# Modulated block: bidirectional gated-memory attention, window pooling, squared-ReLU feed-forward

A Trainium2 kernel in Tile, and a series of changes to it. Each change is traced through the code, then its result is given.

The kernel splits each fp32 operand of its large products into a rounded high part and a remainder, and accumulates three matmuls per term in PSUM. It first builds the normalised input tiles `Hh` and `Hl`, the value rows and the gate columns, then runs four pooling windows while the `gates` generator is advanced between blocks. For each head, `scan(h)` walks 16 chunks through stages `s0` to `s3`, and every second yield advances a `fill` generator that projects queries and keys for the next head or, during the last head, runs `o_proj` for all four heads. Backward states go into `Cb` tiles (17 slots), forward states into `Cf`, and both use one `kv` PSUM slot. DRAM tiles carry results between phases, and the order of accesses to tiles, with the slot counts of each tag, orders the engines.

## The inputs

The reference program's inputs, by name, type and shape:

~~~text
x: float32 [1, 2048, 1024]
c: float32 [1, 1024]
w_ada: float32 [1, 1024, 6144]
b_ada: float32 [1, 6144]
g_mix: float32 [1, 1024]
w_in: float32 [1, 1024, 2576]
b_igate: float32 [1, 2, 4]
b_fgate: float32 [1, 2, 4]
g_head: float32 [1, 512]
w_pool: float32 [1, 4, 128, 128]
pool_scale: float32 [1, 512]
w_out: float32 [1, 1024, 1024]
g_ffn: float32 [1, 1024]
w_ff1: float32 [1, 1024, 4096]
w_ff2: float32 [1, 4096, 1024]
g_final: float32 [1024]
~~~

## The kernel

This version passes the check below.

~~~python
from contextlib import ExitStack
import concourse.bass as bass
import concourse.tile as tile
from concourse import mybir
from concourse.masks import make_identity
from concourse._compat import with_exitstack
F32 = mybir.dt.float32
F32R = mybir.dt.float32r
BF16 = mybir.dt.bfloat16
AF = mybir.ActivationFunctionType
ALU = mybir.AluOpType
PSUM = bass.MemoryType.PSUM
DRAM = bass.MemoryType.DRAM
P = 128
D = 1024
T = 2048
KT = D // P
NT = T // P
NB = T // 512
H = 4
DFF = 4096
NF = DFF // P
EPS = 1e-6
WIN = (2, 4, 8, 16)
NEG = -1.0e30
FILL_NUM, FILL_DEN = 1, 2
VG = 272
@with_exitstack
def block_kernel(ctx, tc, x, x_t, cb, w_ada, b_ada, g_mix, g_ffn, g_head, p_scale, w_col, w_vg,
                 w_v2, w_o, w_1, w_2, w_pool, b_gate, edge, g_fin, out):
    nc = tc.nc
    ve, sc, gp, pe, dma = nc.vector, nc.scalar, nc.gpsimd, nc.tensor, nc.sync.dma_start
    def asf(ap):
        return ap.bitcast(F32)
    const = ctx.enter_context(tc.tile_pool(name="const", bufs=1))
    big = ctx.enter_context(tc.tile_pool(name="big", bufs=8))
    wp = ctx.enter_context(tc.tile_pool(name="wp", bufs=2))
    dram = ctx.enter_context(tc.tile_pool(name="dram", bufs=1, space=DRAM))
    psA = ctx.enter_context(tc.tile_pool(name="psA", bufs=2, space=PSUM))
    def raw(name, n=D):
        t = wp.tile([P, D], F32, tag="raw", name=name, bufs=3)
        return t[:, :n]
    def evt(name):
        return wp.tile([P, 516], F32, tag="ev", name=name, bufs=3)
    def mm(name):
        return psA.tile([P, 512], F32, tag="mm", name=name)
    def tp(name):
        return psA.tile([P, 512], F32, tag="tp", name=name)
    ident = const.tile([P, P], F32, name="ident")
    make_identity(nc, ident)
    ones = const.tile([P, P], F32, name="ones")
    gp.memset(ones, 1.0)
    mhalf = const.tile([P, 4], F32, name="mhalf")
    gp.memset(mhalf, -0.5)
    def small(name, src, n):
        t = const.tile([P, n], F32, name=name)
        dma(t, src)
        return t
    c_bc = wp.tile([P, D], F32, tag="bc", name="c_bc", bufs=1)
    c_row = raw("c_row")[0:1]
    dma(c_row, cb)
    bada = small("bada", b_ada, 48)
    gmix = small("gmix", g_mix, KT)
    mod = const.tile([P, 48], F32, name="mod")
    s1 = const.tile([P, KT], F32, name="s1")
    s2 = const.tile([P, KT], F32, name="s2")
    G2 = const.tile([P, 2, P], F32, name="G2")
    rstd2 = const.tile([P, NT], F32, name="rstd2")
    def late_consts():
        return (small("gffn", g_ffn, KT), small("ghead", g_head, H), small("pscale", p_scale, 4),
                small("bgate", b_gate, 2))
    qT_d = [[dram.tile([P, 512], F32, name=f"qTd{h}_{b}") for b in range(NB)] for h in range(H)]
    kT_d = [[dram.tile([P, 512], F32, name=f"kTd{h}_{b}") for b in range(NB)] for h in range(H)]
    kw_d = [[dram.tile([P, 4, P], F32, name=f"kwd{h}_{b}") for b in range(NB)] for h in range(H)]
    v_d = [dram.tile([H, P, 4, 129], F32, name=f"vd{b}") for b in range(NB)]
    o_d = [dram.tile([P, H, 512], F32, name=f"od{b}") for b in range(NB)]
    hm_d = [dram.tile([P, H, 512], F32, name=f"hmd{b}") for b in range(NB)]
    yb_d = [dram.tile([P, 4, 512], F32, name=f"ybd{b}") for b in range(NB)]
    u_d = dram.tile([P, P], F32, name="ud")
    a_d = dram.tile([P, P], F32, name="ad")
    mod_d = dram.tile([48, P], F32, name="modd")
    wo_d = [dram.tile([P, D], F32, name=f"wod{g}") for g in range(4)]
    x1_d = [dram.tile([P, D], F32, name=f"x1d{i}") for i in range(NT)]
    def mod_col(j, w=None):
        if w is None:
            w = raw(f"ada{j}")
        dma(w, w_ada[j])
        ve.scalar_tensor_tensor(w, w, 1.0, c_bc, ALU.mult, ALU.mult, accum_out=mod[:, j:j + 1])
        ve.tensor_tensor(mod[:, j:j + 1], mod[:, j:j + 1], bada[:, j:j + 1], ALU.add)
    def rstd_of(dst, ss, n, name):
        m = dst.shape[1]
        gp.tensor_scalar(dst, ss, 1.0 / n, EPS, ALU.mult, ALU.add)
        gp.tensor_tensor(dst, dst, mhalf[:, :m], ALU.pow)
    Hh, Hl = [None] * NB, [None] * NB
    with tc.tile_pool(name="pv", bufs=1) as pv, tc.tile_pool(name="psV", bufs=2, space=PSUM) as psV:
        sgc = pv.tile([P, D], F32, tag="xt", name="sgc", bufs=4)
        for n in range(2):
            q = slice(512 * n, 512 * n + 512)
            ps = tp(f"c{n}")
            pe.matmul(ps, ones[0:1, :], c_row[:, q], start=True, stop=True)
            sc.activation(sgc[:, q], ps, AF.Sigmoid)
            ve.tensor_tensor(c_bc[:, q], ps, sgc[:, q], ALU.mult)
        def stats(i, t):
            ss = rstd2[:, i:i + 1]
            junk = evt(f"jk{i}").bitcast(BF16)
            sc.activation(junk[:, :D], t, AF.Square, accum_out=ss)
            rstd_of(ss, ss, D, f"r{i}")
            return ss
        def h_tiles(b):
            Hh[b] = big.tile([P, KT, 512], F32R, tag="big", name=f"Hh{b}")
            Hl[b] = big.tile([P, KT, 512], F32R, tag="big", name=f"Hl{b}")
        def first_block():
            ts = []
            for i in range(4):
                t = pv.tile([P, D], F32, tag="xt", name=f"xt{i}", bufs=4)
                dma(t, x[i * P:(i + 1) * P, :])
                ts.append(t)
            for i in range(4):
                ve.tensor_scalar(ts[i], ts[i], stats(i, ts[i]), None, ALU.mult)
            h_tiles(0)
            return ts
        def later_block(b):
            dg = evt(f"dg{b}")[:, :512].rearrange("p (j n) -> p j n", j=4)
            for j in range(4):
                i = 4 * b + j
                t = raw(f"xs{i}")
                dma(t, x[i * P:(i + 1) * P, :])
                ve.tensor_scalar(dg[:, j], ident, stats(i, t), None, ALU.mult)
            h_tiles(b)
            xk = []
            for q in range(4):
                t = pv.tile([P, 2, 512], F32, tag="xt", name=f"xk{b}_{q}", bufs=4)
                dma(t, x_t[b, 2 * q:2 * q + 2].rearrange("a p n -> p a n"))
                xk += [t[:, 0], t[:, 1]]
            return dg, xk
        def rms_rows(b, dg):
            ps = tp(f"rb{b}")
            for j in range(4):
                pe.matmul(ps[:, j * P:(j + 1) * P], ones, dg[:, j], start=True, stop=True)
            return ps
        def split_k(b, k, src):
            hf = pv.tile([P, 512], F32, tag="hf", name=f"hf{b}_{k}", bufs=2)
            sc.activation(hf, src, AF.Identity, bias=mod[:, k:k + 1], scale=s1[:, k:k + 1])
            sc.copy(Hh[b][:, k, :], hf)
            ve.tensor_tensor(Hl[b][:, k, :], hf, asf(Hh[b][:, k, :]), ALU.subtract)
        def norm_first(ts, k):
            ps = tp(f"xT{k}")
            for j in range(4):
                pe.transpose(ps[:, j * P:(j + 1) * P], ts[j][:, k * P:(k + 1) * P], ident)
            split_k(0, k, ps)
        def norm_later(b, rb, xk, k):
            ve.tensor_tensor(xk[k], xk[k], rb, ALU.mult)
            split_k(b, k, xk[k])
        vgh, vgl, v2h, v2l = [], [], [], []
        def vg_weights():
            for p2 in range(KT // 2):
                r = raw(f"vg{p2}", 2 * VG).rearrange("p (a n) -> p a n", a=2)
                dma(r, w_vg[:, 2 * p2:2 * p2 + 2, :])
                hh = pv.tile([P, 2, VG], F32R, name=f"vgh{p2}")
                hl = pv.tile([P, 2, VG], F32R, name=f"vgl{p2}")
                sc.copy(hh, r)
                ve.tensor_tensor(hl, r, asf(hh), ALU.subtract)
                vgh.extend((hh[:, 0], hh[:, 1]))
                vgl.extend((hl[:, 0], hl[:, 1]))
            for p4 in range(KT // 4):
                r = raw(f"v2{p4}").rearrange("p (a n) -> p a n", a=4)
                dma(r, w_v2[:, 4 * p4:4 * p4 + 4, :])
                hh = wp.tile([P, 4, 256], F32R, tag="whi", name=f"v2h{p4}")
                hl = wp.tile([P, 4, 256], F32R, tag="wlo", name=f"v2l{p4}")
                sc.copy(hh, r)
                gp.tensor_tensor(hl, r, asf(hh), ALU.subtract)
                v2h.extend(hh[:, a] for a in range(4))
                v2l.extend(hl[:, a] for a in range(4))
        vacc = {}
        def vg_mm(i, k):
            b, j = divmod(i, 4)
            if k == 0 and i == 2:
                vacc[i] = (mm(f"vgp{i}"), mm(f"v2p{i}"))
            elif k == 0 and i == 3:
                vacc[i] = (tp(f"vgp{i}"), psV.tile([P, 512], F32, tag="v2", name=f"v2p{i}"))
            elif k == 0:
                vacc[i] = (psV.tile([P, 512], F32, tag="vg", name=f"vgp{i}"),
                           psV.tile([P, 512], F32, tag="v2", name=f"v2p{i}"))
            pa, pb = vacc[i]
            hh, hl = Hh[b][:, k, j * P:(j + 1) * P], Hl[b][:, k, j * P:(j + 1) * P]
            st, en = k == 0, k == KT - 1
            pe.matmul(pa[:, :VG], hh, vgh[k], start=st, stop=False)
            pe.matmul(pb[:, :256], hh, v2h[k], start=st, stop=False)
            pe.matmul(pa[:, :VG], hh, vgl[k], start=False, stop=False)
            pe.matmul(pb[:, :256], hh, v2l[k], start=False, stop=False)
            pe.matmul(pa[:, :VG], hl, vgh[k], start=False, stop=en)
            pe.matmul(pb[:, :256], hl, v2h[k], start=False, stop=en)
        def vg_out(i):
            b, j = divmod(i, 4)
            pa, pb = vacc.pop(i)
            g = G2.rearrange("p w (d h c) -> p d w h c", d=2, h=H)[:, :, :, :, i]
            ve.tensor_copy(g, pa[:, 0:16].rearrange("p (d w h) -> p d w h", d=2, w=2))
            vt = evt(f"vt{i}").rearrange("p (h e) -> p h e", h=H)
            sc.copy(vt[:, 0:2, 0:P], pa[:, 16:VG].rearrange("p (h e) -> p h e", h=2))
            ve.tensor_copy(vt[:, 2:4, 0:P], pb[:, 0:256].rearrange("p (h e) -> p h e", h=2))
            gp.memset(vt[:, :, P:P + 1], 1.0)
            dma(v_d[b][:, :, j, :].rearrange("h p e -> p h e"), vt)
        for k in range(KT):
            if k % 2 == 0:
                ada = big.tile([P, 4, D], F32, tag="big", name=f"ada_{k}")
            mod_col(8 + k, ada[:, 2 * (k % 2)])
            mod_col(k, ada[:, 2 * (k % 2) + 1])
            if k == 0:
                ts = first_block()
            if k == 1:
                vg_weights()
                gffn, ghead, pscale, bgate = late_consts()
            ve.scalar_tensor_tensor(s1[:, k:k + 1], mod[:, 8 + k:9 + k], 1.0, gmix[:, k:k + 1],
                                    ALU.add, ALU.mult)
            norm_first(ts, k)
        for b in range(NB):
            if b + 1 < NB:
                dg, xk = later_block(b + 1)
            for j in range(4):
                for k in range(KT):
                    vg_mm(4 * b + j, k)
                    if j == 0 and k == 5 and b + 1 < NB:
                        rb = rms_rows(b + 1, dg)
                        for q in range(KT):
                            norm_later(b + 1, rb, xk, q)
                vg_out(4 * b + j)
    gstack = ExitStack()
    gc = gstack.enter_context(tc.tile_pool(name="gc", bufs=1))
    vcol = gc.tile([P, P], F32, name="vcol")
    wkcol = gc.tile([P, P], F32, name="wkcol")
    emcol = gc.tile([P, P], F32, name="emcol")
    decb = gc.tile([P, P], F32, name="decb")
    def gate_rows(pg):
        def gt(name, n=P):
            return pg.tile([P, n], F32, name=name)
        li, lf, b_, m_, t0 = gt("g_li"), gt("g_lf"), gt("g_b"), gt("g_m"), gt("g_t")
        ps = tp("gT")
        pe.transpose(ps[:, 0:P], G2[:, 0], ident)
        pe.transpose(ps[:, P:2 * P], G2[:, 1], ident)
        ve.tensor_scalar(li, ps[:, 0:P], bgate[:, 0:1], None, ALU.add)
        ve.tensor_scalar(lf, ps[:, P:2 * P], bgate[:, 1:2], None, ALU.add)
        sc.activation(t0, lf, AF.Abs)
        sc.activation(t0, t0, AF.Exp, scale=-1.0)
        sc.activation(t0, t0, AF.Ln, bias=1.0)
        ve.scalar_tensor_tensor(lf, lf, 0.0, t0, ALU.min, ALU.subtract)
        fw, bw = slice(0, 64), slice(64, 128)
        ve.tensor_tensor_scan(b_[fw], ones[fw], lf[fw], 0.0, ALU.mult, ALU.add)
        ve.tensor_tensor_scan(b_[bw, ::-1], ones[bw], lf[bw, ::-1], 0.0, ALU.mult, ALU.add)
        ve.tensor_tensor_scan(m_[fw], lf[fw], li[fw], NEG, ALU.add, ALU.max)
        ve.tensor_tensor_scan(m_[bw, ::-1], lf[bw, ::-1], li[bw, ::-1], NEG, ALU.add, ALU.max)
        lasts = gt("g_last", 2)
        ve.tensor_copy(lasts[fw, 0:1], b_[fw, P - 1:P])
        ve.tensor_copy(lasts[bw, 0:1], b_[bw, 0:1])
        ve.tensor_copy(lasts[fw, 1:2], m_[fw, P - 1:P])
        ve.tensor_copy(lasts[bw, 1:2], m_[bw, 0:1])
        yield
        ps = tp("gL")
        pe.transpose(ps[0:1, 0:P], lasts[:, 0:1], ident)
        pe.transpose(ps[0:1, P:2 * P], lasts[:, 1:2], ident)
        rows = pg.tile([1, 4, P], F32, name="g_rows")
        ve.tensor_copy(rows[:, 0:2, :], ps[0:1, 0:2 * P].rearrange("p (a n) -> p a n", a=2))
        gp.memset(rows[:, 3, :], 0.0)
        for h in range(H):
            r = slice(h * NT, (h + 1) * NT)
            ve.tensor_tensor_scan(rows[:, 2, r], rows[:, 0, r], rows[:, 1, r], 0.0, ALU.add, ALU.max)
            r = slice(64 + h * NT, 64 + (h + 1) * NT)
            ve.tensor_tensor_scan(rows[:, 2, r][:, ::-1], rows[:, 0, r][:, ::-1],
                                  rows[:, 1, r][:, ::-1], 0.0, ALU.add, ALU.max)
        r2 = rows[:, 2, :].rearrange("p (d h c) -> p d h c", d=2, h=H)
        r3 = rows[:, 3, :].rearrange("p (d h c) -> p d h c", d=2, h=H)
        ve.tensor_copy(r3[:, 0, :, 1:NT], r2[:, 0, :, 0:NT - 1])
        ve.tensor_copy(r3[:, 1, :, 0:NT - 1], r2[:, 1, :, 1:NT])
        yield
        ps = tp("gM")
        pe.transpose(ps[:, 0:1], rows[:, 3, :], ident[0:1, 0:1])
        mp = gt("g_mp", 1)
        ve.tensor_copy(mp, ps[:, 0:1])
        ve.scalar_tensor_tensor(m_, b_, mp, m_, ALU.add, ALU.max)
        u = lf
        v = li
        ve.tensor_tensor(v, li, b_, ALU.subtract)
        ve.tensor_tensor(u, b_, m_, ALU.subtract)
        dma(u_d, u)
        ul = gt("g_ul", 1)
        ve.tensor_copy(ul[fw], u[fw, P - 1:P])
        ve.tensor_copy(ul[bw], u[bw, 0:1])
        a = t0
        sc.activation(a, u, AF.Exp, bias=mp)
        dma(a_d, a)
        wk = b_
        sc.activation(wk, v, AF.Exp, bias=ul)
        sc.activation(m_, m_, AF.Exp, scale=-1.0)
        ve.tensor_copy(ul[fw], a[fw, P - 1:P])
        ve.tensor_copy(ul[bw], a[bw, 0:1])
        dg = lf
        yield
        ps = tp("gC")
        pe.transpose(ps[:, 0:P], v, ident)
        pe.transpose(ps[:, P:2 * P], wk, ident)
        pe.transpose(ps[:, 2 * P:3 * P], m_, ident)
        ve.tensor_copy(vcol, ps[:, 0:P])
        ve.tensor_copy(wkcol, ps[:, P:2 * P])
        ve.tensor_copy(emcol, ps[:, 2 * P:3 * P])
        dd = gt("g_dd")
        ve.tensor_scalar(dd, ident, ul, None, ALU.mult)
        yield
        ps = tp("gD")
        pe.matmul(ps[:, 0:P], ones, dd, start=True, stop=True)
        ve.tensor_copy(decb, ps[:, 0:P])
    def col_weights(ci):
        r = raw(f"wr{ci}").rearrange("p (k n) -> p k n", k=KT)
        dma(r, w_col[ci])
        hh = wp.tile([P, KT, P], F32R, tag="whi", name=f"wh{ci}")
        hl = wp.tile([P, KT, P], F32R, tag="wlo", name=f"wl{ci}")
        sc.copy(hh, r)
        ve.tensor_tensor(hl, r, asf(hh), ALU.subtract)
        return hh, hl
    def col_mm(ci, b, w):
        hh, hl = w
        ps = mm(f"c{ci}_{b}")
        for k in range(KT):
            pe.matmul(ps, hh[:, k], Hh[b][:, k], start=k == 0, stop=False)
            pe.matmul(ps, hh[:, k], Hl[b][:, k], start=False, stop=False)
            pe.matmul(ps, hl[:, k], Hh[b][:, k], start=False, stop=k == KT - 1)
            if k in (2, 5, 7):
                yield
        return ps
    def drain(g):
        while True:
            try:
                next(g)
            except StopIteration as e:
                return e.value
    W0 = {}
    def wk0():
        W0["k"] = col_weights(4)
    def mod_row(j0):
        return mod_d[j0:j0 + KT, :].rearrange("(o a) n -> o (a n)", o=1).broadcast_to([P, D])
    with tc.tile_pool(name="pu", bufs=2) as pu, tc.tile_pool(name="psU", bufs=2, space=PSUM) as psU:
        wpl = pu.tile([P, 4, P], F32, name="wpl", bufs=1)
        dma(wpl, w_pool)
        edgec = pu.tile([P, 64], F32, name="edgec", bufs=1)
        dma(edgec, edge)
        pgs = ExitStack()
        pg = pgs.enter_context(tc.tile_pool(name="pg", bufs=1))
        gates = gate_rows(pg)
        w = col_weights(12)
        for g in range(4):
            win = WIN[g]
            hw = win // 2
            u = pu.tile([P, T + 16], F32, tag="u", name=f"u{g}")
            gp.memset(u[:, 0:8], 0.0)
            gp.memset(u[:, T + 8:T + 16], 0.0)
            for b in range(NB):
                cg = col_mm(12 + g, b, w)
                while True:
                    try:
                        next(cg)
                    except StopIteration as e:
                        ps = e.value
                        break
                if b or g:
                    next(gates, None)
                sc.copy(u[:, 8 + 512 * b:8 + 512 * b + 512], ps)
            w = col_weights(13 + g) if g < 3 else wk0()
            s = pu.tile([P, T + 16], F32, tag="s", name=f"s{g}", bufs=1)
            n = T + 15
            ve.tensor_tensor(s[:, 0:n], u[:, 0:n], u[:, 1:n + 1], ALU.add)
            d = 2
            while d < win:
                n -= d
                ve.tensor_tensor(s[:, 0:n], s[:, 0:n], s[:, d:n + d], ALU.add)
                d *= 2
            s = s[:, 8 - hw:8 - hw + T]
            ve.tensor_tensor(s[:, 0:8], s[:, 0:8], edgec[:, 16 * g:16 * g + 8], ALU.mult)
            ve.tensor_tensor(s[:, T - 8:T], s[:, T - 8:T], edgec[:, 16 * g + 8:16 * g + 16], ALU.mult)
            ve.scalar_tensor_tensor(s, s, 1.0 / win, u[:, 8:8 + T], ALU.mult, ALU.subtract)
            for b in range(NB):
                dma(yb_d[b][:, g, :], s[:, 512 * b:512 * b + 512])
            wr = raw(f"wor{g}")
            dma(wr, w_o[4 + g])
            ve.tensor_scalar(wr, wr, pscale[:, g:g + 1], None, ALU.mult)
            for n in range(2):
                ps = psU.tile([P, 512], F32, tag="y", name=f"wof{g}_{n}")
                pe.matmul(ps, wpl[:, g], wr[:, 512 * n:512 * n + 512], start=True, stop=True)
                e = evt(f"woe{g}_{n}")[:, :512]
                sc.copy(e, ps)
                dma(wo_d[g][:, 512 * n:512 * n + 512], e)
            for j in range(8 * g, 8 * g + 8):
                mod_col(16 + j)
        pgs.close()
        for k in range(KT):
            ve.scalar_tensor_tensor(s2[:, k:k + 1], mod[:, 32 + k:33 + k], 1.0, gffn[:, k:k + 1],
                                    ALU.add, ALU.mult)
    with tc.tile_pool(name="ps_", bufs=2) as sp, tc.tile_pool(name="psS", bufs=1, space=PSUM) as psS:
        def qk_proj(h, C):
            def k_post(b, ps):
                vt = sp.tile([P, 4, 129], F32, tag="va", name=f"va{h}_{b}", bufs=2)
                dma(vt, v_d[b][h])
                e = evt(f"k{h}_{b}")[:, :512]
                sc.copy(e, ps)
                dma(kT_d[h][b], e)
                yield
                pt = tp(f"kn{h}_{b}")
                for j in range(4):
                    pe.transpose(pt[:, j * P:(j + 1) * P], e[:, j * P:(j + 1) * P], ident)
                pt = pt.rearrange("p (c e) -> p c e", c=4)
                r0 = h * NT + 4 * b
                kf = evt(f"kf{h}_{b}")[:, :512].rearrange("p (c e) -> p c e", c=4)
                kb = sp.tile([P, 4, P], F32, tag="kb", name=f"kb{h}_{b}", bufs=1)
                r1 = r0 + 64
                ve.tensor_tensor(kb, pt, wkcol[:, r1:r1 + 4].unsqueeze(2).broadcast_to([P, 4, P]), ALU.mult)
                ve.tensor_tensor(kf, pt, wkcol[:, r0:r0 + 4].unsqueeze(2).broadcast_to([P, 4, P]), ALU.mult)
                dma(kw_d[h][b], kf)
                yield
                for j0 in (3, 1):
                    kv = psS.tile([P, 2, 256], F32, tag="kv", name=f"kvb{h}_{4 * b + j0}")
                    for j in (j0, j0 - 1):
                        c = 4 * b + j
                        if c == 0:
                            break
                        kvj = kv[:, j0 - j, 0:129]
                        pe.matmul(kvj, kb[:, j], vt[:, j], start=True, stop=True)
                        Cn = sp.tile([P, 129], F32, tag="Cb", name=f"Cb{h}_{c}", bufs=17)
                        if c == NT - 1:
                            ve.tensor_copy(Cn, kvj)
                        else:
                            ve.scalar_tensor_tensor(Cn, C[c], decb[:, r1 + j:r1 + j + 1], kvj,
                                                    ALU.mult, ALU.add)
                        C[c - 1] = Cn
                    yield
            def q_post(b, ps):
                e = evt(f"q{h}_{b}")[:, :512]
                sc.mul(e, ps, float(P) ** -0.5)
                dma(qT_d[h][b], e)
            p = iter(())
            if h == 0:
                wk_, wq_ = W0.pop("k"), col_weights(0)
            else:
                wq_, wk_ = col_weights(h), col_weights(4 + h)
            for n in range(2 * NB):
                is_k = (n < NB) == (h == 0)
                b = NB - 1 - n % NB if is_k else n % NB
                g = col_mm(4 + h if is_k else h, b, wk_ if is_k else wq_)
                while True:
                    try:
                        next(g)
                    except StopIteration as e:
                        ps = e.value
                        break
                    next(p, None)
                    yield
                for _ in p:
                    pass
                if is_k:
                    p = k_post(b, ps)
                    next(p)
                else:
                    q_post(b, ps)
            for _ in p:
                yield
        def scan(h, Cb):
            X = {}
            def s0(c):
                b, j = divmod(c, 4)
                if c % 2 == 0:
                    sl = slice(j * P, (j + 2) * P)
                    q2 = sp.tile([P, 2, P], F32, tag="q2", name=f"q2{h}_{c}")
                    dma(q2.rearrange("p a n -> p (a n)"), qT_d[h][b][:, sl])
                    k2 = sp.tile([P, 2, P], F32, tag="k2", name=f"k2{h}_{c}")
                    dma(k2.rearrange("p a n -> p (a n)"), kT_d[h][b][:, sl])
                    w2 = sp.tile([P, 2, P], F32, tag="w2", name=f"w2{h}_{c}")
                    dma(w2, kw_d[h][b][:, j:j + 2, :])
                    v2 = sp.tile([P, 2, 129], F32, tag="v2", name=f"v2{h}_{c}")
                    dma(v2, v_d[b][h, :, j:j + 2, :])
                    for a in range(2):
                        X[c + a] = dict(q=q2[:, a], k=k2[:, a], w=w2[:, a], v=v2[:, a])
                W = sp.tile([P, 2, P], F32, tag="W", name=f"W{h}_{c}", bufs=4)
                A = sp.tile([P, 2, P], F32, tag="A", name=f"A{h}_{c}", bufs=4)
                r0 = h * NT + c
                dma(W, u_d.rearrange("(d r) n -> r d n", d=2)[r0:r0 + 1].broadcast_to([P, 2, P]))
                dma(A, a_d.rearrange("(d r) n -> r d n", d=2)[r0:r0 + 1].broadcast_to([P, 2, P]))
                X[c].update(W=W, A=A)
            def s1(c):
                x_ = X[c]
                W, A = x_["W"], x_["A"]
                r0 = h * NT + c
                gp.affine_select(W[:, 0], W[:, 0], pattern=[[1, P]], compare_op=ALU.is_ge, fill=NEG,
                                 base=0, channel_multiplier=-1)
                gp.affine_select(W[:, 1], W[:, 1], pattern=[[-1, P]], compare_op=ALU.is_ge, fill=NEG,
                                 base=0, channel_multiplier=1)
                sc.activation(W[:, 0], W[:, 0], AF.Exp, bias=vcol[:, r0:r0 + 1])
                sc.activation(W[:, 1], W[:, 1], AF.Exp, bias=vcol[:, 64 + r0:65 + r0])
                S = psS.tile([P, 512], F32, tag="S", name=f"S{h}_{c}")
                pe.matmul(S[:, 0:P], x_["k"], x_["q"], start=True, stop=True)
                ve.tensor_tensor(W, W, S[:, 0:P].unsqueeze(1).broadcast_to([P, 2, P]), ALU.mult)
                ve.tensor_tensor(A, A, x_["q"].unsqueeze(1).broadcast_to([P, 2, P]), ALU.mult)
            def s2(c):
                x_ = X[c]
                W, A, v = x_["W"], x_["A"], x_["v"]
                a = c % 2
                r0 = h * NT + c
                num = psS.tile([P, 2, 256], F32, tag="num", name=f"n{h}_{c}", bufs=2)
                Cf = X.get("C")
                pe.matmul(num[:, 0, 0:129], W[:, 0], v, start=True, stop=c == 0)
                if c > 0:
                    pe.matmul(num[:, 0, 0:129], A[:, 0], Cf, start=False, stop=True)
                pe.matmul(num[:, 1, 0:129], W[:, 1], v, start=True, stop=c == NT - 1)
                if c < NT - 1:
                    pe.matmul(num[:, 1, 0:129], A[:, 1], Cb[c], start=False, stop=True)
                    kv = psS.tile([P, 2, 256], F32, tag="kv", name=f"kvf{h}_{c}")[:, 0, 0:129]
                    pe.matmul(kv, x_["w"], v, start=True, stop=True)
                    Cn = sp.tile([P, 129], F32, tag="Cf", name=f"Cf{h}_{c}")
                    if c == 0:
                        ve.tensor_copy(Cn, kv)
                    else:
                        ve.scalar_tensor_tensor(Cn, Cf, decb[:, r0:r0 + 1], kv, ALU.mult, ALU.add)
                    X["C"] = Cn
                den = sp.tile([P, 2], F32, tag="den", name=f"den{h}_{c}")
                em = emcol.rearrange("p (d r) -> p d r", d=2)[:, :, r0:r0 + 1]
                ve.tensor_tensor(den.unsqueeze(2), num[:, :, P:P + 1], em, ALU.max)
                ve.scalar_tensor_tensor(den.unsqueeze(2), num[:, :, P:P + 1], -1.0, den.unsqueeze(2),
                                        ALU.mult, ALU.max)
                ve.reciprocal(den, den)
                if a == 0:
                    X["hm"] = sp.tile([P, 2, P], F32, tag="hm", name=f"hm{h}_{c}", bufs=2)
                    X["ss"] = sp.tile([P, 2], F32, tag="ss", name=f"hss{h}_{c}")
                hm, ss = X["hm"], X["ss"]
                ve.tensor_scalar(hm[:, a], num[:, 0, 0:P], den[:, 0:1], None, ALU.mult)
                ve.scalar_tensor_tensor(hm[:, a], num[:, 1, 0:P], den[:, 1:2], hm[:, a], ALU.mult, ALU.add)
                jk = sp.tile([P, P], BF16, tag="jk", name=f"jk{h}_{c}", bufs=1)
                sc.activation(jk, hm[:, a], AF.Square, accum_out=ss[:, a:a + 1])
                if a == 1:
                    rstd_of(ss, ss, P, f"hr{h}_{c}")
                    ve.tensor_tensor(hm, hm, ss.unsqueeze(2).broadcast_to([P, 2, P]), ALU.mult)
                    X[c]["hm"] = hm
            def s3(c):
                b, j = divmod(c, 4)
                hm = X[c]["hm"]
                pt = tp(f"hT{h}_{c}")
                pe.transpose(pt[:, 0:P], hm[:, 0], ident)
                pe.transpose(pt[:, P:2 * P], hm[:, 1], ident)
                if j == 1:
                    X["e"] = sp.tile([P, 512], F32, tag="hme", name=f"hme{h}_{b}", bufs=1)
                e = X["e"]
                sc.mul(e[:, (j - 1) * P:(j + 1) * P], pt[:, 0:2 * P], ghead[:, h:h + 1])
                if j == 3:
                    dma(hm_d[b][:, h, :], e)
            s0(0)
            s0(1)
            yield
            s1(0)
            for c in range(NT + 2):
                if c + 2 < NT:
                    s0(c + 2)
                if c + 1 < NT:
                    s1(c + 1)
                yield
                if c < NT:
                    s2(c)
                yield
                if 2 <= c and c % 2 == 1:
                    s3(c - 2)
                yield
        def o_proj(h):
            w = col_weights(8 + h)
            for b in range(NB):
                ps = yield from col_mm(8 + h, b, w)
                e = evt(f"o{h}_{b}")[:, :512]
                sc.copy(e, ps)
                dma(o_d[b][:, h, :], e)
        def chain(*gs):
            for g in gs:
                yield from g
        Cb = [None] * NT
        for _ in qk_proj(0, Cb):
            pass
        for h in range(H):
            Cn = [None] * NT
            if h + 1 < H:
                fill = qk_proj(h + 1, Cn)
            else:
                fill = chain(*(o_proj(i) for i in range(H)))
            n = 0
            for _ in scan(h, Cb):
                n += 1
                if n % FILL_DEN < FILL_NUM:
                    next(fill, None)
            if h + 1 == H:
                mt = tp("modT")
                pe.transpose(mt[0:48, 0:P], mod, ident)
                me = evt("modTe")
                sc.copy(me[0:48, 0:P], mt[0:48, 0:P])
                dma(mod_d, me[0:48, 0:P])
                gt1 = wp.tile([P, D], F32, tag="bc", name="gt1", bufs=1)
                dma(gt1, mod_row(16))
            for _ in fill:
                pass
            Cb = Cn
    gstack.close()
    def tile_T(src, i, dst_h, dst_l, j, pool):
        for q in range(2):
            pt = tp(f"h2T{i}_{q}")
            for r in range(4):
                k = 4 * q + r
                pe.transpose(pt[:, r * P:(r + 1) * P], src[:, k * P:(k + 1) * P], ident)
            hf = evt(f"h2f{i}_{q}")[:, :512]
            for r in range(4):
                k = 4 * q + r
                sc.activation(hf[:, r * P:(r + 1) * P], pt[:, r * P:(r + 1) * P], AF.Identity,
                              bias=mod[:, 24 + k:25 + k], scale=s2[:, k:k + 1])
            f3 = hf.rearrange("p (r n) -> p r n", r=4)
            hh = dst_h[:, 4 * q:4 * q + 4, j * P:(j + 1) * P]
            ve.tensor_copy(hh, f3)
            ve.tensor_tensor(dst_l[:, 4 * q:4 * q + 4, j * P:(j + 1) * P], f3, asf(hh), ALU.subtract)
    H2 = {}
    def h2_tiles(b):
        H2[b] = (big.tile([P, KT, 512], F32R, tag="big", name=f"H2h{b}"),
                 big.tile([P, KT, 512], F32R, tag="big", name=f"H2l{b}"))
    with tc.tile_pool(name="po", bufs=2) as po, tc.tile_pool(name="psO", bufs=4, space=PSUM) as psO:
        woh, wol = {}, {}
        for q in (1, 0):
            hh = big.tile([P, 4, D], F32R, tag="big", name=f"woh{q}")
            hl = big.tile([P, 4, D], F32R, tag="big", name=f"wol{q}")
            for r in range(4):
                w = raw(f"wo{q}_{r}")
                dma(w, w_o[r] if q == 0 else wo_d[r])
                sc.copy(hh[:, r], w)
                ve.tensor_tensor(hl[:, r], w, asf(hh[:, r]), ALU.subtract)
                woh[4 * q + r], wol[4 * q + r] = hh[:, r], hl[:, r]
        Y, XR = {}, {}
        def y_prep(i):
            b, j = divmod(i, 4)
            sl = slice(j * P, (j + 1) * P)
            yh = po.tile([P, KT, P], F32R, tag="yh", name=f"yh{i}")
            yl = po.tile([P, KT, P], F32R, tag="yl", name=f"yl{i}")
            yb = po.tile([P, 4, P], F32, tag="yb", name=f"yb{i}")
            dma(yb, yb_d[b][:, :, sl])
            sc.copy(yh[:, 4:8], yb)
            ve.tensor_tensor(yl[:, 4:8], yb, asf(yh[:, 4:8]), ALU.subtract)
            ob = po.tile([P, 4, P], F32, tag="ob", name=f"ob{i}")
            dma(ob, o_d[b][:, :, sl])
            sc.activation(ob, ob, AF.Sigmoid)
            hb = po.tile([P, 4, P], F32, tag="hb", name=f"hb{i}")
            dma(hb, hm_d[b][:, :, sl])
            ve.tensor_tensor(hb, hb, ob, ALU.mult)
            sc.copy(yh[:, 0:4], hb)
            ve.tensor_tensor(yl[:, 0:4], hb, asf(yh[:, 0:4]), ALU.subtract)
            Y[i] = yh, yl
        def out_mm(i):
            yh, yl = Y.pop(i)
            acc = [psO.tile([P, 512], F32, tag="o", name=f"op{i}_{n}") for n in range(2)]
            for q in range(KT):
                k = (q + 4) % KT
                st, en = q == 0, q == KT - 1
                for n in range(2):
                    pe.matmul(acc[n], yh[:, k], woh[k][:, n * 512:n * 512 + 512], start=st, stop=False)
                for n in range(2):
                    pe.matmul(acc[n], yh[:, k], wol[k][:, n * 512:n * 512 + 512], start=False, stop=False)
                for n in range(2):
                    pe.matmul(acc[n], yl[:, k], woh[k][:, n * 512:n * 512 + 512], start=False, stop=en)
            return acc
        def out_post(i, acc):
            xt = raw(f"xo{i}")
            dma(xt, x[i * P:(i + 1) * P, :])
            xr = po.tile([P, D], F32, tag="xr", name=f"xr{i}")
            for n in range(2):
                s_ = slice(n * 512, n * 512 + 512)
                ve.tensor_tensor(xr[:, s_], acc[n], gt1[:, s_], ALU.mult)
            ve.tensor_tensor(xt, xt, xr, ALU.add)
            dma(x1_d[i], xt)
            sc.activation(xr, xt, AF.Square, accum_out=rstd2[:, i:i + 1])
            rstd_of(rstd2[:, i:i + 1], rstd2[:, i:i + 1], D, f"r2{i}")
            if i < 8:
                ve.tensor_scalar(xr, xt, rstd2[:, i:i + 1], None, ALU.mult)
            XR[i] = xr
        y_prep(0)
        y_prep(1)
        for i in range(NT):
            acc = out_mm(i)
            out_post(i, acc)
            if i + 2 < NT:
                y_prep(i + 2)
            if 1 <= i <= 8:
                b, j = divmod(i - 1, 4)
                if j == 0:
                    h2_tiles(b)
                tile_T(XR[i - 1], i - 1, H2[b][0], H2[b][1], j, po)
    gfin = wp.tile([P, D], F32, tag="bc", name="gfin", bufs=1)
    dma(gfin, g_fin.broadcast_to([P, D]))
    with tc.tile_pool(name="pf", bufs=1) as pf, tc.tile_pool(name="psF", bufs=4, space=PSUM) as psF:
        gt2 = pf.tile([P, D], F32, name="gt2")
        dma(gt2, mod_row(40))
        def ff_weights(src, f, nm, pool, fold):
            r = raw(f"{nm}r{f}")
            dma(r, src[f])
            if fold:
                gp.tensor_tensor(r, r, gt2, ALU.mult)
            hh = pool.tile([P, D], F32R, tag="whi", name=f"{nm}h{f}", bufs=2)
            hl = pool.tile([P, D], F32R, tag="wlo", name=f"{nm}l{f}", bufs=2)
            sc.copy(hh, r)
            ve.tensor_tensor(hl, r, asf(hh), ALU.subtract)
            return hh, hl
        def h2_late(i):
            b, j = divmod(i, 4)
            if j == 0:
                h2_tiles(b)
            xr = raw(f"x1r{i}")
            dma(xr, x1_d[i])
            ve.tensor_scalar(xr, xr, rstd2[:, i:i + 1], None, ALU.mult)
            tile_T(xr, i, H2[b][0], H2[b][1], j, pf)
        def final(t, dst, parts=1):
            ss = pf.tile([P, 2], F32, tag="ss", name=f"fss{t}", bufs=2)
            junk = evt(f"fj{t}").bitcast(BF16)
            n = D // parts
            for p in range(parts):
                sc.activation(junk[:, :n], dst[:, p * n:p * n + n], AF.Square, accum_out=ss[:, p:p + 1])
            if parts == 2:
                ve.tensor_tensor(ss[:, 0:1], ss[:, 0:1], ss[:, 1:2], ALU.add)
            rstd_of(ss[:, 0:1], ss[:, 0:1], D, f"fr{t}")
            for p in range(parts):
                q = slice(p * n, p * n + n)
                ve.scalar_tensor_tensor(dst[:, q], dst[:, q], ss[:, 0:1], gfin[:, q], ALU.mult, ALU.mult)
                dma(out[t * P:(t + 1) * P, q], dst[:, q])
        todo = []
        NC = NF // 2
        for sb in range(2):
            acc = [big.tile([P, 4, D], F32, tag="big", name=f"acc{sb}_{n}") for n in range(2)]
            for i in range(8):
                dma(acc[i // 4][:, i % 4], x1_d[8 * sb + i])
            for fc in range(NC):
                ah, al = {}, {}
                w1 = [ff_weights(w_1, 2 * fc + e, f"a{sb}_", wp, False) for e in range(2)]
                w2 = [ff_weights(w_2, 2 * fc + e, f"b{sb}_", pf, True) for e in range(2)]
                for b in range(2):
                    hh, hl = H2[2 * sb + b]
                    for e in range(2):
                        wh, wl = (w.rearrange("p (k n) -> p k n", k=KT) for w in w1[e])
                        ps = mm(f"f{sb}_{fc}_{b}{e}")
                        for k in range(KT):
                            pe.matmul(ps, wh[:, k], hh[:, k], start=k == 0, stop=False)
                            pe.matmul(ps, wh[:, k], hl[:, k], start=False, stop=False)
                            pe.matmul(ps, wl[:, k], hh[:, k], start=False, stop=k == KT - 1)
                        t = evt(f"t{sb}_{fc}_{b}{e}")[:, :512]
                        sc.activation(t, ps, AF.Relu)
                        ve.scalar_tensor_tensor(t, ps, 0.0, t, ALU.max, ALU.mult)
                        ah[b, e] = pf.tile([P, 512], F32R, tag=f"ah{b}{e}", name=f"ah{sb}_{fc}_{b}{e}")
                        al[b, e] = pf.tile([P, 512], F32R, tag=f"al{b}{e}", name=f"al{sb}_{fc}_{b}{e}")
                        sc.copy(ah[b, e], t)
                        ve.tensor_tensor(al[b, e], t, asf(ah[b, e]), ALU.subtract)
                if sb == 0 and 2 <= fc < 6:
                    h2_late(6 + fc)
                for i in range(8):
                    b, j = divmod(i, 4)
                    sl = slice(j * P, (j + 1) * P)
                    ps = [psF.tile([P, 512], F32, tag="f2", name=f"g{sb}_{fc}_{i}{n}") for n in range(2)]
                    last = sb == 1 and fc == NC - 1 and i == 7
                    for ns in ((0,), (1,)) if last else ((0, 1),):
                        for e in range(2):
                            wh, wl = w2[e]
                            st, en = e == 0, e == 1
                            for n in ns:
                                pe.matmul(ps[n], ah[b, e][:, sl], wh[:, n * 512:n * 512 + 512], start=st, stop=False)
                            for n in ns:
                                pe.matmul(ps[n], ah[b, e][:, sl], wl[:, n * 512:n * 512 + 512], start=False, stop=False)
                            for n in ns:
                                pe.matmul(ps[n], al[b, e][:, sl], wh[:, n * 512:n * 512 + 512], start=False, stop=en)
                    dst = acc[b][:, j]
                    urgent = ExitStack()
                    if last:
                        urgent.enter_context(tc.high_priority())
                    for n in range(2):
                        s_ = slice(n * 512, n * 512 + 512)
                        ve.tensor_tensor(dst[:, s_], ps[n], dst[:, s_], ALU.add)
                    if fc == NC - 1 and sb == 0:
                        if i % 2 == 0:
                            h2_late(12 + i // 2)
                        todo.append((i, dst))
                    elif fc == NC - 1:
                        final(8 + i, dst, 2 if last else 1)
                    elif todo and i % 4 == 3:
                        final(*todo.pop(0))
                    urgent.close()
_OUT = (T, D)
def _layout(a):
    import numpy as np
    def cols(v):
        return np.ascontiguousarray(v.reshape(-1, P).T)
    w_in = a["w_in"][0].reshape(KT, P, 2576).transpose(1, 0, 2)
    order = list(range(0, 1024, P)) + list(range(1536, 2048, P)) + list(range(2064, 2576, P))
    edge = np.ones((4, 16), np.float32)
    for g, w in enumerate(WIN):
        h = w // 2
        for t in range(h):
            edge[g, t] = w / (t + h)
        for t in range(8):
            cnt = min(8 - t, h) + h
            edge[g, 8 + t] = w / cnt
    bg = np.stack([np.repeat(a["b_igate"][0].reshape(-1), NT),
                   np.repeat(a["b_fgate"][0].reshape(-1), NT)], axis=1)
    d = {
        "x": a["x"][0],
        "x_t": a["x"][0].T.reshape(KT, P, NB, 512).transpose(2, 0, 1, 3),
        "cb": a["c"],
        "w_ada": a["w_ada"][0].T.reshape(48, P, D),
        "b_ada": cols(a["b_ada"][0]),
        "g_mix": cols(a["g_mix"][0]),
        "g_ffn": cols(a["g_ffn"][0]),
        "g_head": cols(a["g_head"][0]),
        "p_scale": cols(a["pool_scale"][0]),
        "w_col": np.stack([w_in[:, :, o:o + P] for o in order]),
        "w_vg": np.concatenate([w_in[:, :, 2048:2064], w_in[:, :, 1024:1280]], axis=2),
        "w_v2": w_in[:, :, 1280:1536],
        "w_o": a["w_out"][0].reshape(KT, P, D),
        "w_1": a["w_ff1"][0].reshape(KT, P, NF, P).transpose(2, 1, 0, 3).reshape(NF, P, D),
        "w_2": a["w_ff2"][0].reshape(NF, P, D),
        "w_pool": a["w_pool"][0].transpose(2, 0, 1),
        "b_gate": bg,
        "edge": np.broadcast_to(edge.reshape(1, 64), (P, 64)),
        "g_fin": a["g_final"].reshape(1, D),
    }
    return {k: np.ascontiguousarray(v, dtype=v.dtype) for k, v in d.items()}
def kernel(**inputs):
    import numpy as np
    import concourse.bacc as bacc
    from concourse.bass_utils import run_bass_kernel_spmd
    nc = bacc.Bacc("TRN2", target_bir_lowering=False, num_devices=1)
    arrays, args = {}, []
    for name, v in _layout({k: np.asarray(v) for k, v in inputs.items()}).items():
        arrays[f"in_{name}"] = v
        args.append(nc.dram_tensor(f"in_{name}", v.shape, mybir.dt.from_np(v.dtype),
                                   kind="ExternalInput").ap())
    args.append(nc.dram_tensor("out_0_dram", _OUT, F32, kind="ExternalOutput").ap())
    with tile.TileContext(nc) as tc:
        block_kernel(tc, *args)
    r = run_bass_kernel_spmd(nc, [arrays], core_ids=[0])
    return r.results[0]["out_0_dram"].reshape(1, T, D)
~~~

## The check

Each version is built for the chip and then run in the instruction-level simulator with its race detector on. The run must end, and the outputs must be finite and agree with the reference within bounds. A version can fail by a data race (a PSUM bank conflict among them), a semaphore race, a deadlock, NaN or inf, wrong values, a read of memory that it has not written, or a refusal by the build. The simulator fills memory that was never written with NaN and refuses most reads of bytes that still belong to an earlier tile. Tile gives a tile its slot at its first write; tiles of one tag take their slots in the order in which the code first writes them, while other ready work may be reordered; a deadlock over slots is found when the kernel is built.

## Change 1, to the kernel above

~~~diff
--- before.py
+++ after.py
@@ -24,6 +24,7 @@
 WIN = (2, 4, 8, 16)
 NEG = -1.0e30
 FILL_NUM, FILL_DEN = 1, 2
+MODS = (range(16, 20), range(20, 28), range(28, 38), range(38, 48))
 VG = 272
 @with_exitstack
 def block_kernel(ctx, tc, x, x_t, cb, w_ada, b_ada, g_mix, g_ffn, g_head, p_scale, w_col, w_vg,
@@ -344,8 +345,8 @@
         pgs = ExitStack()
         pg = pgs.enter_context(tc.tile_pool(name="pg", bufs=1))
         gates = gate_rows(pg)
-        w = col_weights(12)
-        for g in range(4):
+        w = col_weights(15)
+        for g in (3, 2, 1, 0):
             win = WIN[g]
             hw = win // 2
             u = pu.tile([P, T + 16], F32, tag="u", name=f"u{g}")
@@ -359,10 +360,12 @@
                     except StopIteration as e:
                         ps = e.value
                         break
-                if b or g:
+                if b or g < 3:
                     next(gates, None)
                 sc.copy(u[:, 8 + 512 * b:8 + 512 * b + 512], ps)
-            w = col_weights(13 + g) if g < 3 else wk0()
+                if b == 1:
+                    wn = col_weights(11 + g) if g else wk0()
+            w = wn
             s = pu.tile([P, T + 16], F32, tag="s", name=f"s{g}", bufs=1)
             n = T + 15
             ve.tensor_tensor(s[:, 0:n], u[:, 0:n], u[:, 1:n + 1], ALU.add)
@@ -386,8 +389,8 @@
                 e = evt(f"woe{g}_{n}")[:, :512]
                 sc.copy(e, ps)
                 dma(wo_d[g][:, 512 * n:512 * n + 512], e)
-            for j in range(8 * g, 8 * g + 8):
-                mod_col(16 + j)
+            for j in MODS[g]:
+                mod_col(j)
         pgs.close()
         for k in range(KT):
             ve.scalar_tensor_tensor(s2[:, k:k + 1], mod[:, 32 + k:33 + k], 1.0, gffn[:, k:k + 1],
@@ -434,13 +437,10 @@
                 sc.mul(e, ps, float(P) ** -0.5)
                 dma(qT_d[h][b], e)
             p = iter(())
-            if h == 0:
-                wk_, wq_ = W0.pop("k"), col_weights(0)
-            else:
-                wq_, wk_ = col_weights(h), col_weights(4 + h)
+            wk_ = W0.pop("k") if h == 0 else col_weights(4 + h)
+            wq_ = col_weights(h)
             for n in range(2 * NB):
-                is_k = (n < NB) == (h == 0)
-                b = NB - 1 - n % NB if is_k else n % NB
+                is_k, b = n < NB, (NB - 1 - n) % NB
                 g = col_mm(4 + h if is_k else h, b, wk_ if is_k else wq_)
                 while True:
                     try:
~~~

The change runs the pooling windows from last to first with the next `col_weights` issued mid-window, redistributes the `mod_col` calls through `MODS`, and puts key blocks before query blocks for every head. Two things are to be checked: whether each `col_weights` prefetch finds `whi` and `wlo` slots whose readers come earlier, and whether `Cb` writes for head h+1 get slots without blocking `scan(h)` through `kv`.

`whi` and `wlo` have `bufs=2`, and their tiles follow the order `v2h0`, `v2h1`, then columns 15, 14, 13, 12, 4. Column 13 takes column 15's slot, last read in window 3's block 3. Column 4 takes column 13's, last read in window 1. Each prefetch waits only on earlier code, so the first place holds.

A head writes 15 `Cb` tiles into 17 slots, so head 1 starts with two free. `next(fill, None)` runs at even n. With keys first, chunks 5 and 4 share one `kv` tile emitted in the twelfth call, n = 24, just after `s2(7)`; `s2(8)` comes at n = 27.

`s2(0)` to `s2(8)` read nine of head 0's tiles; `s2(8)` can, since its `Cf` comes from `s2(7)`. Eleven tiles then fit: chunks 15 to 5. Chunk 4 needs `s2(9)` to read `Cb[9]`. That matmul follows, in the same `num` bank, the one reading `Cf`, which `s2(8)` makes from its own `kv` tile. `kv` has `bufs=1` and stays with the pair until chunk 4 is computed. The circle is closed.

Verdict: it deadlocks.

Result: the version deadlocked.

~~~text
DeadlockException: Deadlock detected!
Tile w20_12_3360 (needed by I-3361, InstDMACopy from kernel.py::473) is waiting for a slot of tag 'w2' of pool 'ps_' (bufs=2); all of that tag's slots are held by w20_10_3225, w20_8_3087.
Tile v20_12_3362 (needed by I-3363, InstDMACopy from kernel.py::475) is waiting for a slot of tag 'v2' of pool 'ps_' (bufs=2); all of that tag's slots are held by v20_10_3227, v20_8_3089.
Tile kvf0_8_3275 (needed by I-3276, InstMatmult from kernel.py::512) is waiting for a slot of tag 'kv' of pool 'psS' (bufs=1); all of that tag's slots are held by kvb1_5_3209.
[cut]
~~~

## Change 2, to the kernel above

~~~diff
--- before.py
+++ after.py
@@ -24,6 +24,7 @@
 WIN = (2, 4, 8, 16)
 NEG = -1.0e30
 FILL_NUM, FILL_DEN = 1, 2
+MODS = (range(16, 20), range(20, 28), range(28, 38), range(38, 48))
 VG = 272
 @with_exitstack
 def block_kernel(ctx, tc, x, x_t, cb, w_ada, b_ada, g_mix, g_ffn, g_head, p_scale, w_col, w_vg,
@@ -344,8 +345,8 @@
         pgs = ExitStack()
         pg = pgs.enter_context(tc.tile_pool(name="pg", bufs=1))
         gates = gate_rows(pg)
-        w = col_weights(12)
-        for g in range(4):
+        w = col_weights(15)
+        for g in (3, 2, 1, 0):
             win = WIN[g]
             hw = win // 2
             u = pu.tile([P, T + 16], F32, tag="u", name=f"u{g}")
@@ -359,10 +360,12 @@
                     except StopIteration as e:
                         ps = e.value
                         break
-                if b or g:
+                if b or g < 3:
                     next(gates, None)
                 sc.copy(u[:, 8 + 512 * b:8 + 512 * b + 512], ps)
-            w = col_weights(13 + g) if g < 3 else wk0()
+                if b == 1:
+                    wn = col_weights(11 + g) if g else wk0()
+            w = wn
             s = pu.tile([P, T + 16], F32, tag="s", name=f"s{g}", bufs=1)
             n = T + 15
             ve.tensor_tensor(s[:, 0:n], u[:, 0:n], u[:, 1:n + 1], ALU.add)
@@ -386,8 +389,8 @@
                 e = evt(f"woe{g}_{n}")[:, :512]
                 sc.copy(e, ps)
                 dma(wo_d[g][:, 512 * n:512 * n + 512], e)
-            for j in range(8 * g, 8 * g + 8):
-                mod_col(16 + j)
+            for j in MODS[g]:
+                mod_col(j)
         pgs.close()
         for k in range(KT):
             ve.scalar_tensor_tensor(s2[:, k:k + 1], mod[:, 32 + k:33 + k], 1.0, gffn[:, k:k + 1],
~~~

The change walks the pooling windows from last to first, issues the next window's `col_weights` after its second block, and spreads the `mod_col` calls unevenly through `MODS`. Two things are to be checked: whether `w` and `W0["k"]` hold the right columns in `whi` and `wlo` slots that earlier readers have released, and whether `MODS` fills every `mod` column from 16 to 47 before `s2` reads it.

The loop starts with `w = col_weights(15)` and uses it as `col_mm(12 + g, b, w)` with g = 3. At `b == 1` it issues `col_weights(11 + g)`, so windows 2, 1 and 0 get columns 14, 13 and 12, and window 0 calls `wk0()` for column 4, which head 0 pops. `w = wn` stands after the block loop, so blocks 2 and 3 still use the current weights.

`whi` and `wlo` have two slots each. Column 14 follows `v2h1`, whose matmuls are all emitted earlier. Column 13 takes column 15's slot, 12 takes 14's and 4 takes 13's; each of those was last read in block 3 of the previous window. No wait points forward.

`MODS` holds 4 + 8 + 10 + 10 = 32 indices, 16 to 47 without gap or repeat, and the reversed g visits each range once. `s2` reads columns 32 to 39 after the loop. Each `ada` tile in `raw` (three slots) is released by its own `scalar_tensor_tensor`, so ten in a row simply rotate. Both places hold.

Verdict: it passes the check.

Result: the version passed the check.

## Change 3, to the kernel above

~~~diff
--- before.py
+++ after.py
@@ -434,13 +434,10 @@
                 sc.mul(e, ps, float(P) ** -0.5)
                 dma(qT_d[h][b], e)
             p = iter(())
-            if h == 0:
-                wk_, wq_ = W0.pop("k"), col_weights(0)
-            else:
-                wq_, wk_ = col_weights(h), col_weights(4 + h)
+            wk_ = W0.pop("k") if h == 0 else col_weights(4 + h)
+            wq_ = col_weights(h)
             for n in range(2 * NB):
-                is_k = (n < NB) == (h == 0)
-                b = NB - 1 - n % NB if is_k else n % NB
+                is_k, b = n < NB, (NB - 1 - n) % NB
                 g = col_mm(4 + h if is_k else h, b, wk_ if is_k else wq_)
                 while True:
                     try:
@@ -457,8 +454,6 @@
                     next(p)
                 else:
                     q_post(b, ps)
-            for _ in p:
-                yield
         def scan(h, Cb):
             X = {}
             def s0(c):
~~~

The change makes `qk_proj` run all key blocks before all query blocks for every head, both in descending order, and removes its closing loop over `p`. Two things are to be checked: whether `Cb` tiles of head h+1 get slots without holding the `kv` buffer that `scan(h)` needs to release them, and whether the last `k_post` is fully emitted before `qk_proj` returns.

Head 0 leaves 15 `Cb` tiles in 17 slots, so head 1 has two free. `next(fill, None)` runs at even n, and `s2(c)` is emitted at n = 3 + 3c. Each `col_mm` yields three times, and a `k_post` runs during the following block. Keys first therefore puts the `kv` tile of chunks 5 and 4 into the twelfth call, n = 24, after `s2(7)` and before `s2(8)`.

`s2(8)` takes `Cf` from `s2(7)`, so it still reads `Cb[8]`. Nine releases plus two free slots hold chunks 15 to 5. Chunk 4, the twelfth tile, needs `s2(9)` to read `Cb[9]`. In the same `num` bank that matmul stands behind `A[:, 0], Cf`. This `Cf` needs the `kv` tile of `s2(8)`, while the only `kv` slot stays with the pair until chunk 4 is computed. Each waits on the next.

The removed loop does no harm: the last `k_post` (b = 0) is advanced during block n = 4 and exhausted by `for _ in p: pass` there. The deadlock is at `Cb` and `kv`.

Verdict: it deadlocks.

Result: the version deadlocked.

~~~text
DeadlockException: Deadlock detected!
Tile w20_12_3360 (needed by I-3361, InstDMACopy from kernel.py::468) is waiting for a slot of tag 'w2' of pool 'ps_' (bufs=2); all of that tag's slots are held by w20_10_3225, w20_8_3087.
Tile v20_12_3362 (needed by I-3363, InstDMACopy from kernel.py::470) is waiting for a slot of tag 'v2' of pool 'ps_' (bufs=2); all of that tag's slots are held by v20_10_3227, v20_8_3089.
Tile kvf0_8_3275 (needed by I-3276, InstMatmult from kernel.py::507) is waiting for a slot of tag 'kv' of pool 'psS' (bufs=1); all of that tag's slots are held by kvb1_5_3209.
[cut]
~~~

## Change 4, to the kernel above

~~~diff
--- before.py
+++ after.py
@@ -50,7 +50,7 @@
     make_identity(nc, ident)
     ones = const.tile([P, P], F32, name="ones")
     gp.memset(ones, 1.0)
-    mhalf = const.tile([P, 4], F32, name="mhalf")
+    mhalf = const.tile([P, NT], F32, name="mhalf")
     gp.memset(mhalf, -0.5)
     def small(name, src, n):
         t = const.tile([P, n], F32, name=name)
@@ -68,7 +68,7 @@
     rstd2 = const.tile([P, NT], F32, name="rstd2")
     def late_consts():
         return (small("gffn", g_ffn, KT), small("ghead", g_head, H), small("pscale", p_scale, 4),
-                small("bgate", b_gate, 2))
+                small("bgate", b_gate, 2), small("edgec", edge, 64))
     qT_d = [[dram.tile([P, 512], F32, name=f"qTd{h}_{b}") for b in range(NB)] for h in range(H)]
     kT_d = [[dram.tile([P, 512], F32, name=f"kTd{h}_{b}") for b in range(NB)] for h in range(H)]
     kw_d = [[dram.tile([P, 4, P], F32, name=f"kwd{h}_{b}") for b in range(NB)] for h in range(H)]
@@ -101,7 +101,7 @@
             sc.activation(sgc[:, q], ps, AF.Sigmoid)
             ve.tensor_tensor(c_bc[:, q], ps, sgc[:, q], ALU.mult)
         def stats(i, t):
-            ss = rstd2[:, i:i + 1]
+            ss = pv.tile([P, 1], F32, tag="ss", name=f"ss{i}", bufs=4)
             junk = evt(f"jk{i}").bitcast(BF16)
             sc.activation(junk[:, :D], t, AF.Square, accum_out=ss)
             rstd_of(ss, ss, D, f"r{i}")
@@ -176,8 +176,6 @@
             b, j = divmod(i, 4)
             if k == 0 and i == 2:
                 vacc[i] = (mm(f"vgp{i}"), mm(f"v2p{i}"))
-            elif k == 0 and i == 3:
-                vacc[i] = (tp(f"vgp{i}"), psV.tile([P, 512], F32, tag="v2", name=f"v2p{i}"))
             elif k == 0:
                 vacc[i] = (psV.tile([P, 512], F32, tag="vg", name=f"vgp{i}"),
                            psV.tile([P, 512], F32, tag="v2", name=f"v2p{i}"))
@@ -209,7 +207,7 @@
                 ts = first_block()
             if k == 1:
                 vg_weights()
-                gffn, ghead, pscale, bgate = late_consts()
+                gffn, ghead, pscale, bgate, edgec = late_consts()
             ve.scalar_tensor_tensor(s1[:, k:k + 1], mod[:, 8 + k:9 + k], 1.0, gmix[:, k:k + 1],
                                     ALU.add, ALU.mult)
             norm_first(ts, k)
@@ -332,15 +330,13 @@
             except StopIteration as e:
                 return e.value
     W0 = {}
-    def wk0():
-        W0["k"] = col_weights(4)
+    def wq0():
+        W0["q"] = col_weights(0)
     def mod_row(j0):
         return mod_d[j0:j0 + KT, :].rearrange("(o a) n -> o (a n)", o=1).broadcast_to([P, D])
     with tc.tile_pool(name="pu", bufs=2) as pu, tc.tile_pool(name="psU", bufs=2, space=PSUM) as psU:
         wpl = pu.tile([P, 4, P], F32, name="wpl", bufs=1)
         dma(wpl, w_pool)
-        edgec = pu.tile([P, 64], F32, name="edgec", bufs=1)
-        dma(edgec, edge)
         pgs = ExitStack()
         pg = pgs.enter_context(tc.tile_pool(name="pg", bufs=1))
         gates = gate_rows(pg)
@@ -362,7 +358,7 @@
                 if b or g:
                     next(gates, None)
                 sc.copy(u[:, 8 + 512 * b:8 + 512 * b + 512], ps)
-            w = col_weights(13 + g) if g < 3 else wk0()
+            w = col_weights(13 + g) if g < 3 else wq0()
             s = pu.tile([P, T + 16], F32, tag="s", name=f"s{g}", bufs=1)
             n = T + 15
             ve.tensor_tensor(s[:, 0:n], u[:, 0:n], u[:, 1:n + 1], ALU.add)
@@ -393,8 +389,16 @@
             ve.scalar_tensor_tensor(s2[:, k:k + 1], mod[:, 32 + k:33 + k], 1.0, gffn[:, k:k + 1],
                                     ALU.add, ALU.mult)
     with tc.tile_pool(name="ps_", bufs=2) as sp, tc.tile_pool(name="psS", bufs=1, space=PSUM) as psS:
-        def qk_proj(h, C):
-            def k_post(b, ps):
+        def q_proj(h):
+            w = W0.pop("q") if h == 0 else col_weights(h)
+            for b in range(NB):
+                ps = yield from col_mm(h, b, w)
+                e = evt(f"q{h}_{b}")[:, :512]
+                sc.mul(e, ps, float(P) ** -0.5)
+                dma(qT_d[h][b], e)
+        def k_proj(h, C):
+            w = col_weights(4 + h)
+            def post(b, ps):
                 vt = sp.tile([P, 4, 129], F32, tag="va", name=f"va{h}_{b}", bufs=2)
                 dma(vt, v_d[b][h])
                 e = evt(f"k{h}_{b}")[:, :512]
@@ -429,19 +433,9 @@
                                                     ALU.mult, ALU.add)
                         C[c - 1] = Cn
                     yield
-            def q_post(b, ps):
-                e = evt(f"q{h}_{b}")[:, :512]
-                sc.mul(e, ps, float(P) ** -0.5)
-                dma(qT_d[h][b], e)
             p = iter(())
-            if h == 0:
-                wk_, wq_ = W0.pop("k"), col_weights(0)
-            else:
-                wq_, wk_ = col_weights(h), col_weights(4 + h)
-            for n in range(2 * NB):
-                is_k = (n < NB) == (h == 0)
-                b = NB - 1 - n % NB if is_k else n % NB
-                g = col_mm(4 + h if is_k else h, b, wk_ if is_k else wq_)
+            for b in range(NB - 1, -1, -1):
+                g = col_mm(4 + h, b, w)
                 while True:
                     try:
                         next(g)
@@ -452,11 +446,8 @@
                     yield
                 for _ in p:
                     pass
-                if is_k:
-                    p = k_post(b, ps)
-                    next(p)
-                else:
-                    q_post(b, ps)
+                p = post(b, ps)
+                next(p)
             for _ in p:
                 yield
         def scan(h, Cb):
@@ -573,12 +564,12 @@
             for g in gs:
                 yield from g
         Cb = [None] * NT
-        for _ in qk_proj(0, Cb):
+        for _ in chain(q_proj(0), k_proj(0, Cb)):
             pass
         for h in range(H):
             Cn = [None] * NT
             if h + 1 < H:
-                fill = qk_proj(h + 1, Cn)
+                fill = chain(q_proj(h + 1), k_proj(h + 1, Cn))
             else:
                 fill = chain(*(o_proj(i) for i in range(H)))
             n = 0
@@ -766,9 +757,6 @@
                             for n in ns:
                                 pe.matmul(ps[n], al[b, e][:, sl], wh[:, n * 512:n * 512 + 512], start=False, stop=en)
                     dst = acc[b][:, j]
-                    urgent = ExitStack()
-                    if last:
-                        urgent.enter_context(tc.high_priority())
                     for n in range(2):
                         s_ = slice(n * 512, n * 512 + 512)
                         ve.tensor_tensor(dst[:, s_], ps[n], dst[:, s_], ALU.add)
@@ -780,7 +768,6 @@
                         final(8 + i, dst, 2 if last else 1)
                     elif todo and i % 4 == 3:
                         final(*todo.pop(0))
-                    urgent.close()
 _OUT = (T, D)
 def _layout(a):
     import numpy as np
~~~

The change splits `qk_proj` into `q_proj` and `k_proj` with queries first, moves `stats` scratch and `edgec` to other pools, widens `mhalf`, returns the fourth row tile to `psV`, and drops the raised priority. Two things are to be checked: whether `vgp3` gets a `vg` slot that `vg_out` has freed, and whether `k_proj(h + 1)` gets `Cb` slots that `scan(h)` can release.

Tags `vg` and `v2` have `bufs=2` in `psV`. Row tiles 0 and 1 take both slots of each, and tile 2 uses `mm`. Tile 3 is the third `vg` tile, so `vgp3` needs the slot of `vgp0`. Its readers are the `ve.tensor_copy` into `g` and the `sc.copy` into `vt` of `vg_out(0)`, emitted three row tiles earlier. The `sc.copy` needs an `ev` slot for `vt`, and that tag's older holders `dg1` and the `jk` tiles finish in code before `vg_out(0)`. `v2p3` waits on `vg_out(0)` in the same way, so the slot comes free.

`q_proj(h + 1)` yields 12 times, so `k_proj(h + 1)` starts in the thirteenth `next(fill, None)`. Its `Cb` pairs come in calls 17, 18, 20, 21, 23, 24 and 26, and the single tile in call 27, at n twice the call number. With 2 of 17 slots free, they need 0, 2, 4, 6, 8, 10, 12 and 13 releases. `s2(c)` stands at n = 3 + 3c, so 11, 12, 13, 14, then 15 reads of `Cb` come earlier in the code. No `Cb` write holds `kv` waiting for a later `s2`. Both places hold.

Verdict: it passes the check.

Result: the version passed the check.
